# A change to a kernel

A Trainium2 kernel in Tile. Each change is traced through the code before it is run; then its result is given, and at the end why.

## The inputs

From the reference program:

~~~python
D_MODEL = 1024
BATCH = 1
SEQ = 512
DEPTH = 1
CHUNK = 64
QBLK = 128
MEM_LEN = 256
EPS = 1e-6
POOL_WIDTH = D_MODEL // 4
POOL_GROUPS = 4
POOL_GDIM = POOL_WIDTH // POOL_GROUPS
POOL_WINDOWS = (2, 4, 8, 16)
RWKV_WIDTH = D_MODEL // 4
RWKV_HEAD = 64
RWKV_HEADS = RWKV_WIDTH // RWKV_HEAD
D_DECAY_LORA = 64
D_AAA_LORA = 64
D_GATE_LORA = 128
RWKV_COLS = 3 * RWKV_WIDTH + D_DECAY_LORA + D_AAA_LORA + D_GATE_LORA
RWKV_SPLITS = tuple(int(i) for i in np.cumsum(
    [RWKV_WIDTH, RWKV_WIDTH, RWKV_WIDTH, D_DECAY_LORA, D_AAA_LORA]))
RWKV_GN_EPS = 64e-5
DIFF_WIDTH = D_MODEL // 2
DIFF_HEADS = 4
DIFF_VDIM = DIFF_WIDTH // DIFF_HEADS
DIFF_QK = DIFF_VDIM // 2
DIFF_COLS = 3 * DIFF_WIDTH
P_IN = POOL_WIDTH + RWKV_COLS + DIFF_COLS
XA_HEADS = 4
XA_HEAD = D_MODEL // XA_HEADS
D_FF = 2816
CONV_W = 3
kernel_name = "hybrid_pool_rwkv7_diffattn_streaming_encoder"
F32 = jnp.float32
~~~

The reference program's inputs, by name, type and shape:

~~~text
x: float32 [1, 512, 1024]
mem: float32 [1, 256, 1024]
mix_norm_g: float32 [1, 1024]
w_in: float32 [1, 1024, 2816]
pool_w: float32 [1, 4, 64, 64]
pool_scale: float32 [1, 256]
rwkv_mu: float32 [1, 1024]
rwkv_w0: float32 [1, 256]
rwkv_w2: float32 [1, 64, 256]
rwkv_a0: float32 [1, 256]
rwkv_a2: float32 [1, 64, 256]
rwkv_g2: float32 [1, 128, 256]
rwkv_k_k: float32 [1, 256]
rwkv_k_a: float32 [1, 256]
rwkv_r_k: float32 [1, 4, 64]
rwkv_ln_w: float32 [1, 256]
rwkv_ln_b: float32 [1, 256]
diff_q_norm: float32 [1, 2, 64]
diff_k_norm: float32 [1, 2, 64]
diff_lq1: float32 [1, 64]
diff_lk1: float32 [1, 64]
diff_lq2: float32 [1, 64]
diff_lk2: float32 [1, 64]
diff_subln: float32 [1, 128]
w_out: float32 [1, 1024, 1024]
xa_norm_g: float32 [1, 1024]
mem_norm_g: float32 [1, 1024]
xa_wq: float32 [1, 1024, 1024]
xa_wk: float32 [1, 1024, 1024]
xa_wv: float32 [1, 1024, 1024]
xa_wo: float32 [1, 1024, 1024]
xa_q_norm: float32 [1, 256]
xa_k_norm: float32 [1, 256]
ffn_norm_g: float32 [1, 1024]
ffn_w_up: float32 [1, 1024, 5632]
ffn_conv_w: float32 [1, 3, 2816]
ffn_conv_b: float32 [1, 2816]
ffn_w_down: float32 [1, 2816, 1024]
~~~

## The kernel

This version passes the check below. Parts that the changes do not touch are left out, as marked.

~~~python
import math
from contextlib import ExitStack
import numpy as np
import concourse.bass as bass
import concourse.tile as tile
from concourse import mybir
from concourse._compat import with_exitstack
F32 = mybir.dt.float32
F32R = mybir.dt.float32r
AF = mybir.ActivationFunctionType
ALU = mybir.AluOpType
AX = mybir.AxisListType
P = 128
S = 512
D = 1024
NK = D // P
M = 256
H = 4
C = 64
NC = S // C
FF = 2816
NF = FF // P
EPS = 1e-6
GN_EPS = 64e-5
CDEC = math.exp(-0.5)
LAMBDA_INIT = 0.8 - 0.6 * math.exp(0.0)
NEG = -1e30
_PCOLS = [("mix_norm_g", 8), ("xa_norm_g", 8), ("mem_norm_g", 8), ("ffn_norm_g", 8),
# ... lines 29 to 36 left out
NPC = _o
MC = {"pool_w": 0, "wa2": 256, "g2": 512, "lqk": 768}
NMC = 768 + 256
CC = {"ident": 0, "mask": 128, "bones": 256, "ones": 384, "cnt": 512, "invw": 544}
NCC = 546
# ... lines 42 to 46 left out
    c[:, 128:192] = j <= t
    c[:, 192:256] = j < t
    same = (p[:, None] // 64) == (p[None, :] // 64)
    c[:, 256:384] = same
    c[:, 384:512] = 1.0
    w = np.array([[2, 8], [4, 16]], np.float32)[p // 64]
    c[:, 512:544] = (1.0 / np.minimum(np.arange(16)[None, None, :] + 1, w[:, :, None])).reshape(P, 32)
    c[:, 544:546] = 1.0 / w
    kl = np.broadcast_to(np.arange(S)[None, :] - 384, (P, S))
    b = -np.abs(p[:, None] - kl).astype(np.float32)
    b[(kl >= 64) & (p[:, None] < 64)] = NEG
    return c, np.ascontiguousarray(b)
def _pack(inputs):
    I = {k: np.asarray(v) for k, v in inputs.items()}
    f = {k: v[0] for k, v in I.items()}
    cols = []
    for n, w in _PCOLS:
        cols.append(f[n].reshape(w, P).T)
    pvec = np.concatenate(cols, 1)
    z64 = np.zeros((64, 64), np.float32)
    pw = f["pool_w"]
    pool = [np.block([[pw[2 * i], z64], [z64, pw[2 * i + 1]]]) for i in range(2)]
    wa2 = np.concatenate([f["rwkv_w2"], f["rwkv_a2"]], 0)
    lqk = np.concatenate([f["diff_lq1"], f["diff_lk1"], f["diff_lq2"], f["diff_lk2"]])
    pmat = np.concatenate(pool + [wa2, f["rwkv_g2"], np.tile(lqk[None], (P, 1))], 1)
    def fgroup(w, c0, ko):
        g = w[:, c0:c0 + 256].reshape(-1, P, 256)[list(ko)].transpose(1, 0, 2)
        return [g[:, 0:4].reshape(P, 1024), g[:, 4:8].reshape(P, 1024)]
    def tgroup(w):
        g = w.reshape(-1, P, 512).transpose(1, 0, 2)
        return [g[:, 2 * i:2 * i + 2].reshape(P, 1024) for i in range(g.shape[1] // 2)]
    def fpair(w, c0, c1, ko):
        a, b = fgroup(w, c0, ko), fgroup(w, c1, ko)
        return [a[0], b[0], a[1], b[1]]
    std = tuple(range(8))
    u = []
    wi = f["w_in"]
    for c0 in (1024, 256, 512, 768):
        u += fgroup(wi, c0, std)
    qk = [np.concatenate([wi[:, 1280 + c:1536 + c], wi[:, 1792 + c:2048 + c]], 1) for c in (0, 256)]
    one = lambda us: [[x] for x in us]
    kv = []
    for w in ("xa_wk", "xa_wv"):
        for c0 in (0, 512):
            us = tgroup(f[w][:, c0:c0 + 512])
            kv += [us[0:2], us[2:4]]
    mix = {"A": one(tgroup(qk[0])), "V": one(tgroup(wi[:, 2304:2816])), "B": one(tgroup(qk[1])),
           "z": one(fgroup(wi, 0, std)),
           "K": kv,
           "w": one(fpair(f["w_out"], 0, 256, std) + fpair(f["w_out"], 512, 768, std))}
    for name in MIX:
        if name in mix:
            u += mix[name].pop(0)
    for w, ko in ((f["xa_wq"], std), (f["xa_wo"], std)):
        u += fpair(w, 0, 256, ko) + fpair(w, 512, 768, ko)
    for g in range(11):
        u += fpair(f["ffn_w_up"], g * 256, FF + g * 256, std)
    wd = f["ffn_w_down"].reshape(NF // 2, 2, P, 2, 512)
    wdown = np.stack([wd[:, 0, :, 0], wd[:, 0, :, 1], wd[:, 1, :, 1], wd[:, 1, :, 0]], 1)
    wpack = np.stack(u, 0)
    cst, bias = _consts()
    return {
        "xt": np.ascontiguousarray(I["x"][0].T),
        "memt": np.ascontiguousarray(I["mem"][0].T),
        "wp": np.ascontiguousarray(wpack),
        "wd": np.ascontiguousarray(wdown),
        "pvec": np.ascontiguousarray(pvec),
        "pmat": np.ascontiguousarray(pmat),
        "cst": cst,
        "bias": bias,
    }
WCFG = (3, 4, 5, 5, 2)
TB = {"xh": 8, "xl": 9, "d": 16, "r": 18, "t": 5, "b": 5, "p": 4, "kv": 8}
WARM = 8
XS, LAG = 4, 3
MIX = ("iiiAAiiAAiiViVVVtjztqsyuzsjsyjsoajcBBoamconBpucjpmmBucmuccqKssccsgKsqkkososoKseogKkfsq1Ken"
       "ossoKfsxensofooxfxxfKk2fnefxKwxfxwwwwxwww1H2QQQQRSQST1RT2STSQQQRSOTOSTORO21TOSOTSTXOOXXXXX"
       "XXN")
class _Weights:
    def __init__(self, tc, pool, wp, ahead, nraw, nhi, nlo, parts=1):
        self.tc, self.nc, self.pool, self.wp = tc, tc.nc, pool, wp
        self.ahead, self.nraw, self.nhi, self.nlo, self.parts = ahead, nraw, nhi, nlo, parts
        self.n = wp.shape[0]
        self.next = self.used = 0
        self.got = {}
    def load(self):
        nc, m = self.nc, 1024 // self.parts
        i, j = divmod(self.next, self.parts)
        with self.tc.high_priority():
            raw = self.pool.tile([P, m], F32, name=f"wr{i}_{j}", tag="wraw", bufs=self.nraw)
            hi = self.pool.tile([P, m], F32R, name=f"wh{i}_{j}", tag="whi", bufs=self.nhi)
            lo = self.pool.tile([P, m], F32R, name=f"wl{i}_{j}", tag="wlo", bufs=self.nlo)
            dma = nc.sync.dma_start(raw, self.wp[i, :, j * m:(j + 1) * m]).ins
            nc.scalar.activation(hi, raw, AF.Copy)
            nc.vector.tensor_tensor(lo, raw, hi.bitcast(F32), ALU.subtract)
        self.got.setdefault(i, []).append((hi, lo))
        self.next += 1
        return dma
    def ensure(self, upto):
        while self.next < (min(upto, self.n - 1) + 1) * self.parts:
            self.load()
    def get(self, width):
        i = self.used
        self.used += 1
        self.ensure(i + self.ahead)
        return [(h[:, c:c + width], l[:, c:c + width]) for h, l in self.got.pop(i)
                for c in range(0, h.shape[1], width)]
@with_exitstack
def trunk_body(ctx: ExitStack, tc: tile.TileContext, A):
    nc = tc.nc
    xt, memt, out = A["xt"], A["memt"], A["out"]
    cp = ctx.enter_context(tc.tile_pool(name="cp", bufs=1))
    keep = ctx.enter_context(tc.tile_pool(name="keep", bufs=1))
    sbx = ExitStack()
    sb = sbx.enter_context(tc.tile_pool(name="sb", bufs=1))
    pp = ctx.enter_context(tc.tile_pool(name="pp", bufs=1, space=bass.MemoryType.PSUM))
    cnt = [0]
    def slot(tag, bufs, shape=(P, 512), dt=F32, nm=None):
        cnt[0] += 1
        pool = keep if tag in ("d", "t", "r", "rb") else sb
        return pool.tile(list(shape), dt, name=f"{nm or tag}_{cnt[0]}", tag=tag, bufs=bufs)
    def xh(dt=F32R, shape=(P, 512)):
        return slot("xh", TB["xh"], shape, dt)
    def xl(dt=F32R, shape=(P, 512)):
        return slot("xl", TB["xl"], shape, dt)
    def dsl(dt=F32, shape=(P, 512)):
        return slot("d", TB["d"], shape, dt)
    def rs(dt=F32, shape=(P, 512)):
        return slot("r", TB["r"], shape, dt)
    def ts(dt=F32, shape=(P, 512)):
        return slot("t", TB["t"], shape, dt)
    def bs(dt=F32, shape=(P, 1024)):
        return slot("b", TB["b"], shape, dt)
    def pslot(dt=F32R, shape=(P, 512)):
        return slot("p", TB["p"], shape, dt)
    def kvs(dt=F32, shape=(P, 512)):
        return slot("kv", TB["kv"], shape, dt)
    def small(role, shape, bufs=4):
        return slot("s_" + role, bufs, shape)
    def ps(tag, nm=None):
        cnt[0] += 1
        if tag in ("a0", "a1"):
            return pp.tile([P, 512], F32, name=f"{nm or 'ps'}_{cnt[0]}", tag=tag, bufs=1)
        return pp.tile([P, 512], F32, name=f"{nm or 'ps'}_{cnt[0]}", tag=tag, bufs=2)
    def pr(nm=None):
        return ps("pr", nm)
    def pd(nm=None):
        return ps("pd", nm)
    pre_el = []
    V, G, ACT, PE = nc.vector, nc.gpsimd, nc.scalar, nc.tensor
    mm = PE.matmul
    wz = sb.tile([P, 512], mybir.dt.bfloat16, name="wz")
    G.memset(wz, 0.0)
    pt = ps("pr", "warm")
    for _ in range(WARM):
        mm(pt, wz[:, 0:P], wz, start=True, stop=True)
    W = _Weights(tc, keep, A["wp"], *WCFG)
    pv = cp.tile([P, NPC], F32, name="pv")
    cs = cp.tile([P, NCC], F32, name="cs")
    pm = sb.tile([P, NMC], F32, name="pm")
    def pcol(n, i=0):
        return pv[:, PC[n] + i:PC[n] + i + 1]
    pre_sig = nc.scalar.preload_act_table_set("sigmoid_and_others")
    def after(ins, earlier):
        tc.add_manual_dep(ins, earlier.name, mybir.DependencyInfo(
            mybir.DependencyClass.NoSync, mybir.DependencyReason.DATA), reason="table order")
    xraw, xn, order = [], [], []
    for k in range(NK):
        with tc.high_priority():
            t = rs()
            order.append(nc.sync.dma_start(t, xt[k * P:(k + 1) * P, :]).ins)
        xraw.append(t)
        if k == 0:
            with tc.high_priority():
                order.append(nc.sync.dma_start(pv, A["pvec"]).ins)
        if k in (0, 2, 4, 6):
            order.append(W.load())
    for _ in range(2):
        order.append(W.load())
    with tc.high_priority():
        order.append(nc.sync.dma_start(cs, A["cst"]).ins)
    for _ in range(2):
        order.append(W.load())
    with tc.high_priority():
        order.append(nc.sync.dma_start(pm, A["pmat"]).ins)
    for a, b in zip(order, order[1:]):
        after(b, a)
    def cc(n, w=P):
        return cs[:, CC[n]:CC[n] + w]
    ident, ones = cc("ident"), cc("ones")
    mhalf = cp.tile([P, 8], F32, name="mhalf")
    G.memset(mhalf, -0.5)
    epst = cp.tile([P, 2], F32, name="epst")
    G.memset(epst[:, 0:1], EPS)
    G.memset(epst[:, 1:2], GN_EPS)
    def split(src, dhi, dlo, scale=None):
        if scale is None:
            ins = ACT.activation(dhi, src, AF.Copy)
            V.tensor_tensor(dlo, src, dhi.bitcast(F32), ALU.subtract)
        else:
            ins = ACT.activation(dhi, src, AF.Copy, scale=scale)
            V.scalar_tensor_tensor(dlo, src, scale, dhi.bitcast(F32), ALU.mult, ALU.subtract)
        return ins.ins
    sig_ins, el_ins = [], []
    def act_sg(*a, **k):
        sig_ins.append(ACT.activation(*a, **k).ins)
    def act_el(*a, **k):
        with tc.issue_after(pre_el[0]):
            el_ins.append(ACT.activation(*a, **k).ins)
    def mm3(out, lh, ll, rh, rl, start, stop):
        mm(out, lh, rh, start=start, stop=False)
        mm(out, lh, rl, start=False, stop=False)
        mm(out, ll, rh, start=False, stop=stop)
    def funit(pts, acts, ks, first, last):
        w = W.get(256)
        n = len(ks)
        order = ([(c, j) for c in range(2) for j in range(n)] if last
                 else [(c, j) for j in range(n) for c in range(2)])
        for c, j in order:
            ah, al = acts[ks[j]]
            sl = slice(c * P, (c + 1) * P)
            mm3(pts[c][:, 0:ah.shape[1]], w[j][0][:, sl], w[j][1][:, sl], ah, al,
                first and j == 0, last and j == n - 1)
    def fgroup(acts, evac, tags):
        pts = [ps(t) for t in tags]
        ks = range(8)
        funit(pts, acts, ks[0:4], True, False)
        funit(pts, acts, ks[4:8], False, True)
        for c in range(2):
            evac(c, pts[c])
    def tgroup(acts, nt, evac):
        pts = []
        def step(u):
            if u == 0:
                pts.extend(ps(t) for t in ("a0", "a1", "b", "b"))
            w = W.get(512)
            order = ([(t, j) for t in range(nt) for j in range(2)] if u == 3
                     else [(t, j) for j in range(2) for t in range(nt)])
            for t, j in order:
                k = 2 * u + j
                ah, al = acts[k]
                sl = slice(t * P, (t + 1) * P)
                mm3(pts[t], ah[:, sl], al[:, sl], w[j][0], w[j][1], k == 0, k == 7)
            if u == 3:
                for t in range(nt):
                    evac(t, pts[t])
        return [lambda u=u: step(u) for u in range(4)]
    def sumsq(tiles, n, alloc, eng=V, behind=()):
        tot = None
        for k, t in enumerate(tiles):
            sq = alloc(F32, (P, n))
            ins = ACT.activation(sq, t, AF.Square).ins
            if behind:
                after(ins, behind[k])
            if tot is None:
                tot = sq
            else:
                eng.tensor_tensor(tot, tot, sq, ALU.add)
        return tot
    def colsum(tot, n, tag="pr"):
        pt = ps(tag, "colsum")
        for i in range(n // P):
            mm(pt[:, 2 * i:2 * i + 2], tot[:, i * P:(i + 1) * P], ones[:, 0:2],
               start=True, stop=True)
        return pt.rearrange("p (i two) -> p i two", two=2)[:, 0:n // P, 0]
    def rstd_cols(tot, n, nm, tag="pr"):
        nt = n // P
        ms = cp.tile([P, nt], F32, name=f"{nm}_ms")
        V.tensor_scalar(ms, colsum(tot, n, tag), 1.0 / D, EPS, ALU.mult, ALU.add)
        r = cp.tile([P, nt], F32, name=f"{nm}_rstd")
        G.tensor_tensor(r, ms, mhalf[:, 0:nt], ALU.pow)
        return r
    def bcast_cols(r, n, dst):
        nt = n // P
        pt = pr("bc")
        dg = kvs(F32, (P, nt, P))
        V.tensor_tensor(dg, ident.unsqueeze(1).to_broadcast([P, nt, P]),
                        r.unsqueeze(2).to_broadcast([P, nt, P]), ALU.mult)
        mm(pt[:, 0:n], ones, dg.rearrange("p t q -> p (t q)"), start=True, stop=True)
        ACT.activation(dst, pt[:, 0:n], AF.Copy)
    his = []
    for k in range(NK):
        hi, lo = xh(), xl()
        his.append(split(xraw[k], hi, lo, pcol("mix_norm_g", k)))
        xn.append((hi, lo))
    his = [his[min(k + LAG, NK - 1)] for k in range(NK)]
    xtot, xtot2 = sumsq(xraw[0:XS], S, rs, V, his[0:XS]), sumsq(xraw[XS:], S, rs, V, his[XS:])
    V.tensor_tensor(xtot, xtot, xtot2, ALU.add)
    with tc.high_priority():
# ... lines 336 to 338 left out
    rs2 = cp.tile([P, 4], F32, name="rs2")
    V.scalar_tensor_tensor(rs2, rstd_x, 1.0 / 64, rstd_x, ALU.mult, ALU.mult)
    mu1 = cp.tile([P, 8], F32, name="mu1")
    V.tensor_scalar(mu1, pv[:, PC["rwkv_mu"]:PC["rwkv_mu"] + 8], -1.0, 1.0, ALU.mult, ALU.add)
    def shiftmix(pt, mi, dst):
        zb = kvs()
        V.tensor_tensor(zb, pt, rbx, ALU.mult)
        ACT.activation(dst, zb, AF.Copy, scale=mu1[:, mi:mi + 1])
        V.scalar_tensor_tensor(dst[:, 1:S], zb[:, 0:S - 1], pcol("rwkv_mu", mi), dst[:, 1:S],
                               ALU.mult, ALU.add)
    def r3(a):
        return a.rearrange("p (c t) -> p c t", t=C)
    RA = [bs(F32, (P, NC, 128)) for _ in range(2)]
    VT = [rs() for _ in range(2)]
    KB = [bs(F32, (P, NC, 128)) for _ in range(2)]
    zr, zk = [None, None], [None, None]
    lora = {}
    def ev_lora(c, pt):
        t = rs()
        shiftmix(pt, 6 + c, t)
        if c == 0:
            act_sg(t[0:64], t[0:64], AF.Tanh)
            lora["wa"] = t
        else:
            sg = rs()
            act_sg(sg, t, AF.Sigmoid)
            lora["g"] = sg
    def ev_r(c, pt):
        zr[c] = rs()
        shiftmix(pt, c, zr[c])
    fgroup(xn, ev_lora, ("a0", "a1"))
    fgroup(xn, ev_r, ("b", "b"))
    pcum, pinv, av = [], [], []
    pend = cp.tile([P, 2, NC], F32, name="pend")
    wa2 = pm[:, MC["wa2"]:MC["wa2"] + 256]
    for p in range(2):
        cl = slice(p * P, (p + 1) * P)
        pt = pr("ua")
        mm(pt, wa2[64:128, cl], lora["wa"][64:128], start=True, stop=True)
        a = rs()
        act_sg(a, pt, AF.Sigmoid, bias=pcol("rwkv_a0", p))
# ... lines 380 to 384 left out
    for p in range(2):
        cl = slice(p * P, (p + 1) * P)
        pt = pr("uw")
        mm(pt, wa2[0:64, cl], lora["wa"][0:64], start=True, stop=True)
        s = kvs()
        act_sg(s, pt, AF.Sigmoid, bias=pcol("rwkv_w0", p))
# ... lines 391 to 405 left out
    def ev_k(c, pt):
        zk[c] = rs()
        shiftmix(pt, 2 + c, zk[c])
    def ev_v(c, pt):
        shiftmix(pt, 4 + c, VT[c])
    fgroup(xn, ev_k, ("pd", "pd"))
    fgroup(xn, ev_v, ("a0", "a1"))
    def tr_rows(dst, q, src):
        pt = pd("tr")
        pv4 = pt.rearrange("p (c h t) -> p c h t", c=2, h=2)
        n = dst.shape[0]
        for c in range(2):
            for p in range(2):
                PE.transpose(pv4[0:n, c, p, :], src(p, 2 * q + c), ident)
        ACT.activation(dst.rearrange("p c h t -> p (c h t)"), pt[0:n], AF.Copy)
    AV = [rs(F32, (P, 2, H, 64)) for _ in range(4)]
    def v_tr():
        for q in range(4):
            tr_rows(AV[q][64:128], q, lambda p, cg: VT[p][:, cg * C:(cg + 1) * C])
# ... lines 425 to 428 left out
        pt = pr("kkn")
# ... lines 430 to 449 left out
        pt = pr("bonus")
        mm(pt, bo, rk, start=True, stop=True)
# ... lines 452 to 455 left out
    TR, TA = [], ([], [])
    BK = []
# ... lines 458 to 480 left out
    RT = [rs() for _ in range(2)]
    for p in range(2):
        ACT.activation(r3(RT[p]), RA[p][:, :, 0:64], AF.Copy)
    def trv(c, p):
        return TR[c // 2][:, 2 * (c % 2) + p]
    def tav(c, h):
        return TA[h % 2][c // 4][:, c % 4, h // 2, :]
    W0 = []
    for q in range(4):
        pt = pr("W0")
# ... lines 491 to 504 left out
    def inv_start():
        NT = bs(F32, (64, 32, 32))
        for q2 in range(2):
            for hh in range(2):
                for q in range(2):
                    o = q * 32
                    dst = NT[o:o + 32, :, 16 * q2 + hh:16 * q2 + 16:2].rearrange("p t s -> p s t")
                    src = TA[hh][q2].rearrange("p c h t -> p (c h) t")[o:o + 32, :, o:o + 32]
                    if q == 0:
                        G.tensor_copy(dst, src)
                    else:
                        ACT.activation(dst, src, AF.Copy)
        Mi = inv["M"] = bs(F32, (64, 32, 32))
        V.transpose(Mi.rearrange("p t j -> p (t j)"), NT.rearrange("p t s -> p (t s)"))
        inv["tmp"] = bs(F32, (64, 32, 32))
    def inv_rows(lo, hi):
        Mi, tmp = inv["M"], inv["tmp"]
        for j in range(lo, hi):
            n = 31 - j
            a0 = Mi[:, j + 1:32, j:j + 1].to_broadcast([64, n, j])
            a1 = Mi[:, j:j + 1, 0:j].to_broadcast([64, n, j])
            o = tmp[:, 0:n, 0:j]
            V.tensor_tensor(o, a0, a1, ALU.mult)
            V.tensor_tensor(Mi[:, j + 1:32, 0:j], Mi[:, j + 1:32, 0:j], o, ALU.add)
    Y, X1 = [], []
# ... lines 530 to 544 left out
    def ev_qk(which):
        def f(t, pt):
# ... lines 547 to 549 left out
            o3 = o.rearrange("p (g e) -> p g e", e=64)
            sq = ts()
            ACT.activation(sq, o, AF.Square)
            ms = small("ms", (P, 8))
# ... lines 554 to 562 left out
    def ev_v2(t, pt):
        hi, lo = dsl(F32R), dsl(F32R)
        split(pt, hi, lo, rstd_x[:, t:t + 1])
        vd.append((hi, lo))
    bias = slot("bias", 1)
    after(nc.sync.dma_start(bias, A["bias"]).ins, order[-1])
    lam = cp.tile([P, 1], F32, name="lam")
    l2 = cp.tile([P, 2], F32, name="lam2")
# ... lines 571 to 577 left out
    gq = cp.tile([P, 8], F32, name="gq")
# ... lines 579 to 582 left out
    qz = [[sb.tile([P, 512], F32R, name=f"qz{c}{i}", tag=f"qz{c}{i}", bufs=1) for i in range(2)]
# ... lines 584 to 587 left out
    def qk_t(h):
        hp, hl = h // 2, h % 2
        qk = None
        for w, gcol in ((0, gq[:, 4 + h:5 + h]), (1, pcol("diff_k_norm"))):
            pt = pd("qkT")
            for t in range(4):
                c0 = 256 * w + hl * P
                PE.transpose(pt[:, t * P:(t + 1) * P], qkn[hp, t][:, c0:c0 + P], ident)
            if w:
                hi, lo = dsl(F32R), dsl(F32R)
                split(pt, hi, lo, gcol)
                qk = (hi, lo)
            else:
                for c in range(2):
                    rows = slice(64 * c, 64 * c + 64)
                    split(pt[rows], qz[c][0][rows], qz[c][1][rows], gcol[rows])
        return qk
    po, sc0 = {}, {}
    def diff_s(h, i):
# ... lines 607 to 610 left out
        for c in range(2):
            st = pr("S") if h == 0 else ps("b", "S")
            qs = slice(i * P, (i + 1) * P)
            mm3(st[:, 0:n], qz[c][0][:, qs], qz[c][1][:, qs], qk[0][:, 0:n], qk[1][:, 0:n], True, True)
            s = ts()
            V.tensor_tensor_reduce(s[:, 0:n], st[:, 0:n], bias[:, 384 - P * i:S],
                                   -(0.25 ** (h + 1)), 3e38, ALU.add, ALU.min, nmx[:, c:c + 1])
# ... lines 618 to 623 left out
        if i >= 2:
            ACT.activation(sc[1][:, 0:n], sc[1][:, 0:n], AF.Copy, scale=rz[:, 1:2])
        else:
            V.tensor_scalar(sc[1][:, 0:n], sc[1][:, 0:n], rz[:, 1:2], None, ALU.mult)
        V.scalar_tensor_tensor(sc[0][:, 0:n], sc[0][:, 0:n], rz[:, 0:1], sc[1][:, 0:n],
                               ALU.mult, ALU.subtract)
        sc0[h, i] = sc[0]
    def diff_o(h, pair, keys):
        if h not in po:
            po[h] = pd("o") if h == 0 else pr("o")
        pt, m, cols = pd("pT"), 0, []
        for b in keys:
            qs = [i for i in pair if i >= b]
# ... lines 637 to 641 left out
        split(pt[:, 0:m], ph[:, 0:m], pl[:, 0:m])
        hs = slice(h * P, (h + 1) * P)
        for b, c, q0, n in cols:
            mm3(po[h][:, q0:q0 + n], vd[b][0][:, hs], vd[b][1][:, hs], ph[:, c:c + n], pl[:, c:c + n],
                b == 0, b == pair[1])
    def diff_norm(h):
        y, iv = (slot("y", 1) if h == 0 else dsl()), ts()
        ACT.activation(iv, po[h], AF.Square)
        pt = pd("ss") if h < 2 else pr("ss")
        mm(pt, ones, iv, start=True, stop=True)
        iv = ts()
        act_el(iv, pt, AF.Ln, scale=1.0 / P, bias=epst[:, 0:1])
        act_el(iv, iv, AF.Exp, scale=-0.5)
        V.scalar_tensor_tensor(y, po[h], gq[:, 1:2], iv, ALU.mult, ALU.mult)
        ydf.append(y)
    TX, U0, ATs = [], [], []
    def tx(i):
        if i == 0:
            TX.append(bs(F32, (64, 32, 32)))
        pt = pr("TX")
        p3 = pt.rearrange("p (s t) -> p s t", t=32)
        for s in range(16):
            g = 16 * i + s
            mm(p3[32:64, s, :], tav(g // 4, g % 4)[0:32, 32:64], X1[0][0:32, g, :],
               start=True, stop=True)
        ACT.activation(TX[0][32:64, 16 * i:16 * i + 16, :], p3[32:64], AF.Copy)
    def y12(i):
        pt = pr("Y12")
        p3 = pt.rearrange("p (s t) -> p s t", t=32)
        for s in range(16):
            g = 16 * i + s
            mm(p3[0:32, s, :], TX[0][32:64, g, :], Y[i][32:64, s, 32:64], start=True, stop=True)
        ACT.activation(Y[i][0:32, :, 32:64], p3[0:32], AF.Copy)
    def u0(q):
        pt = pr("U0")
        p4 = pt.rearrange("p (c h v) -> p c h v", c=2, h=4)
        for c in range(2):
            for h in range(H):
                s = (2 * q + c) * 4 + h
                mm(p4[0:64, c, h, :], Y[s // 16][:, s % 16, :], W0[q][:, c, h, :],
                   start=True, stop=True)
        if q % 2 == 0:
            U0.append(bs(F32, (64, 4, H, 64)))
        ACT.activation(U0[-1][:, (2 * q) % 4:(2 * q) % 4 + 2], p4[0:64], AF.Copy)
    def at(q):
        if q == 0:
            ATs.append(sb.tile([P, 2 * NC * 64 + 64], F32, name="at", tag="at", bufs=1))
            G.memset(ATs[0][:, 2 * NC * 64:], 0.0)
        pt = pr("AT")
# ... lines 691 to 700 left out
    def z_pool(i):
        if i == 0:
            zpt.extend(ps("b") for _ in range(2))
            funit(zpt, xn, range(0, 4), True, False)
            return
        funit(zpt, xn, range(4, 8), False, True)
        for pt in zpt:
            u = slot("zp", 2)
            V.tensor_tensor(u, pt, rbx, ALU.mult)
            zp.append(u)
    mn, mtot = [], []
    rsm = cp.tile([P, 2], F32, name="rsm")
    rm = {}
    def mem_split(k):
        t = mraw[k]
        hi, lo = xh(F32R, (P, 2, M)), xh(F32R, (P, 2, M))
        for a in range(2):
            split(t[:, a], hi[:, a], lo[:, a], pcol("mem_norm_g", 2 * k + a))
            mn.append((hi[:, a], lo[:, a]))
    def mem_stats(k):
        if k == 4:
            rm[0] = rstd_cols(mtot[0], M, "m", "pd")
            V.scalar_tensor_tensor(rsm, rm[0], 1.0 / M, rm[0], ALU.mult, ALU.mult)
            return
        sq = ts(F32, (P, 2, M))
        ACT.activation(sq, mraw[k], AF.Square)
        if k == 0:
            mtot.append(slot("mtot", 1, (P, M)))
            G.tensor_tensor(mtot[0], sq[:, 0], sq[:, 1], ALU.add)
        else:
            G.tensor_tensor(mtot[0], mtot[0], sq[:, 0], ALU.add)
            G.tensor_tensor(mtot[0], mtot[0], sq[:, 1], ALU.add)
    Shs = []
    cpair = cc("bones")
    def sview(c):
        return Shs[(c - 1) // 4][:, (c - 1) % 4]
    yT = []
    def chunk(c):
# ... lines 739 to 743 left out
        U = AV[q][0:64, cl]
        if c == 0:
            V.tensor_copy(U, U0[0][:, 0])
        else:
            pt = pr("U")
            for p in range(2):
# ... lines 750 to 754 left out
        if c < NC - 1:
# ... lines 756 to 764 left out
            if c == 0:
                V.tensor_tensor(sview(1), p3, dk, ALU.mult)
            else:
                sd = slot("sd", 2, (P, 2, P))
                V.tensor_tensor(sd, p3, sview(c), ALU.add)
# ... lines 770 to 787 left out
        pt = pr("gnm")
# ... lines 789 to 793 left out
        pt = pr("gnv")
        mm(pt, cc("bones"), sq, start=True, stop=True)
        iv = rs()
        act_el(iv, pt, AF.Ln, scale=1.0 / 64, bias=epst[:, 1:2])
        act_el(iv, iv, AF.Exp, scale=-0.5)
        V.tensor_tensor(yc, yc, iv, ALU.mult)
        ACT.activation(yc, yc, AF.Identity, scale=pcol("rwkv_ln_w", p), bias=pcol("rwkv_ln_b", p))
        V.tensor_tensor(yc, yc, bonus[p], ALU.add)
        pt = pr("gate")
        mm(pt, pm[:, MC["g2"] + p * P:MC["g2"] + (p + 1) * P], lora["g"], start=True, stop=True)
        V.tensor_tensor(yc, yc, pt, ALU.mult)
        yrw.append(yc)
    ypl = []
    def win(dst, src, d, rows=slice(0, P)):
        G.tensor_tensor(dst[rows, d:S], src[rows, d:S], src[rows, 0:S - d], ALU.add)
        G.tensor_copy(dst[rows, 0:d], src[rows, 0:d])
    def pool_half(i):
        u = zp[i]
        up = slice(64, P)
        b0, b1 = kvs(), kvs()
        if i == 0:
            win(b0, u, 1)
            win(b1, b0, 2, up)
            G.tensor_copy(b0[up], b1[up])
        else:
            win(b0, u, 1)
            win(b1, b0, 2)
            win(b0, b1, 4)
            win(b1, b0, 8, up)
            G.tensor_copy(b0[up], b1[up])
        t16 = small("t16", (P, 16), 2)
        G.tensor_tensor(t16, b0[:, 0:16], cs[:, CC["cnt"] + 16 * i:CC["cnt"] + 16 * i + 16],
                        ALU.mult)
        V.scalar_tensor_tensor(b1, b0, cs[:, CC["invw"] + i:CC["invw"] + i + 1], u,
                               ALU.mult, ALU.subtract)
        G.tensor_tensor(b1[:, 0:16], t16, u[:, 0:16], ALU.subtract)
        pt = pd("pool")
        mm(pt, pm[:, i * P:(i + 1) * P], b1, start=True, stop=True)
        ACT.activation(u, pt, AF.Copy, scale=pcol("pool_scale", i))
        ypl.append(u)
    mpt = []
    def mgroup(i, tags):
        if i % 2 == 0:
            mpt[:] = [ps(t, "kv") for t in tags]
        for u in range(2):
            w = W.get(512)
            last = i % 2 and u
            for t, j in ([(t, j) for t in range(2) for j in range(2)] if last
                         else [(t, j) for j in range(2) for t in range(2)]):
                k = 4 * (i % 2) + 2 * u + j
                ah, al = mn[k]
                sl = slice(t * P, (t + 1) * P)
                mm3(mpt[t], ah[:, sl], al[:, sl], w[j][0], w[j][1], k == 0, k == 7)
    KTr, Vr, kr = [], [], {}
    def k_rows(i):
        mgroup(i, ("a0", "a1"))
        if i % 2:
            kt = [kvs() for _ in range(2)]
            for t in range(2):
                ACT.activation(kt[t], mpt[t], AF.Copy)
            for h in (i - 1, i):
                kr[h] = [x[:, (h % 2) * M:(h % 2 + 1) * M] for x in kt]
    def k_norm(h):
        k, kq = kr[h], kvs(F32, (P, 2, M))
        ss, r = small("kss", (P, 2)), small("kr", (P, 2))
        for t in range(2):
            ACT.activation(kq[:, t], k[t], AF.Square, accum_out=ss[:, t:t + 1])
        V.tensor_tensor(ss, ss, rsm, ALU.mult)
        V.tensor_scalar(ss, ss, EPS, None, ALU.add)
        G.tensor_tensor(r, ss, mhalf[:, 0:2], ALU.pow)
        V.tensor_tensor(r, r, rm[0], ALU.mult)
        for t in range(2):
            V.tensor_scalar(k[t], k[t], r[:, t:t + 1], None, ALU.mult)
    def k_t(h):
        k = kr.pop(h)
        pt = pd("kT")
        p4 = pt.rearrange("p (j m) -> p j m", j=2)
        for t in range(2):
            for j in range(2):
                PE.transpose(p4[:, j, t * P:(t + 1) * P], k[t][:, j * P:(j + 1) * P], ident)
        kt = xl(F32, (P, 2, M))
        for j in range(2):
            ACT.activation(kt[:, j], p4[:, j], AF.Copy, scale=pcol("xa_k_norm", j))
        KTr.append(kt)
    def v_rows(i):
        mgroup(i, ("a0", "a1"))
        if i % 2:
            v = [xl(F32, (P, 2, M)) for _ in range(2)]
            for t in range(2):
                for h in range(2):
                    ACT.activation(v[h][:, t], mpt[t][:, h * M:(h + 1) * M], AF.Copy,
                                   scale=rm[0][:, t:t + 1])
            Vr.extend(v)
    steps = {
        "i": [inv_start] + [lambda a=a: inv_rows(a, a + 5) for a in range(1, 31, 5)] + [inv_end],
        "A": tgroup(xn, 4, ev_qk(0)), "V": tgroup(xn, 4, ev_v2), "B": tgroup(xn, 4, ev_qk(1)),
        "t": [lambda i=i: tx(i) for i in range(2)], "y": [lambda i=i: y12(i) for i in range(2)],
        "u": [lambda q=q: u0(q) for q in range(4)], "a": [lambda q=q: at(q) for q in range(2)],
        "z": [lambda i=i: z_pool(i) for i in range(2)],
        "m": [lambda k=k: mem_split(k) for k in range(4)],
        "j": [lambda k=k: mem_stats(k) for k in range(5)],
        "c": [lambda c=c: chunk(c) for c in range(NC)],
        "g": [lambda p=p: group_norm(p) for p in range(2)],
        "p": [lambda i=i: pool_half(i) for i in range(2)],
        "K": [lambda h=h: k_rows(h) for h in range(H)] + [lambda h=h: v_rows(h) for h in range(H)],
        "k": [lambda h=h: k_norm(h) for h in range(H)],
        "e": [lambda h=h: k_t(h) for h in range(H)],
        "q": [lambda h=h: qks.update({h: qk_t(h)}) for h in range(H)],
        "s": [lambda h=h, i=i: diff_s(h, i) for h in range(H) for i in range(4)],
        "o": [lambda h=h, b=b: diff_o(h, *b) for h in range(H) for b in (((0, 1), (0, 1)), ((2, 3), (0, 1)), ((2, 3), (2, 3)))],
        "n": [lambda h=h: diff_norm(h) for h in range(H)],
        "f": [lambda k=k: feat(k) for k in range(8)],
    }
    feats = {}
    def feat(k):
        y = ypl[k] if k < 2 else yrw[k - 2] if k < 4 else ydf[k - 4]
        hi, lo = rs(F32R), rs(F32R)
        split(y, hi, lo)
        feats[k] = (hi, lo)
    def fpair_steps(acts, evac):
        pts = []
        def step(u):
            if u == 0:
                pts.extend(ps(t) for t in ("a0", "a1", "b", "b"))
            g = 2 * (u % 2)
            funit(pts[g:g + 2], acts, range(4 * (u // 2), 4 * (u // 2) + 4), u < 2, u >= 2)
            if u >= 2:
                for c in (g, g + 1):
                    evac(c, pts[c])
        return [lambda u=u: step(u) for u in range(4)]
    h1, h1n, xres = {}, {}, {}
    def x_load(k):
        xres[k] = ts()
        nc.scalar.dma_start(xres[k], xt[k * P:(k + 1) * P, :])
    def ev_h1(base):
        def f(c, pt):
            k = base + c
            t = xh(F32)
            V.tensor_tensor(t, pt, xres[k], ALU.add)
            hi, lo = dsl(F32R), dsl(F32R)
            split(t, hi, lo, pcol("xa_norm_g", k))
            h1[k] = t
            h1n[k] = (hi, lo)
        return f
    rs21 = cp.tile([P, 4], F32, name="rs21")
    gx = cp.tile([P, 2], F32, name="gx")
    G.tensor_scalar(gx, pv[:, PC["xa_q_norm"]:PC["xa_q_norm"] + 2], 1.0 / 16, None, ALU.mult)
    r1 = {}
    def h1_stats():
        r1[0] = rstd_cols(sumsq([h1[k] for k in range(8)], S, ts), S, "h1")
        V.scalar_tensor_tensor(rs21, r1[0], 1.0 / M, r1[0], ALU.mult, ALU.mult)
    on, KT, Vm, qs, qr = {}, {}, {}, {}, {}
    def k_split(h):
        kt = bs(F32R, (P, 2, 2, M))
        split(KTr[h], kt[:, 0], kt[:, 1])
        KT[h] = (kt[:, 0], kt[:, 1])
    def v_split(h):
        hi, lo = rs(F32R, (P, 2, M)), rs(F32R, (P, 2, M))
        split(Vr[h], hi, lo)
        Vm[h] = (hi, lo)
    def ev_q(base):
        def f(c, pt):
            hi, lo = rs(F32R), rs(F32R)
            split(pt, hi, lo, gx[:, c % 2:c % 2 + 1])
            sq = ts()
            ACT.activation(sq, pt, AF.Square)
            qs[base + c] = (hi, lo, sq)
        return f
    def q_stats(h):
        s0, s1 = qs[2 * h][2], qs[2 * h + 1][2]
        V.tensor_tensor(s0, s0, s1, ALU.add)
        ms = small("qms", (P, 4))
        V.tensor_tensor(ms, colsum(s0, S), rs21, ALU.mult)
        r = small("qr", (P, 4))
        V.tensor_scalar(ms, ms, EPS, None, ALU.add)
        G.tensor_tensor(r, ms, mhalf[:, 0:4], ALU.pow)
        V.tensor_tensor(r, r, r1[0], ALU.mult)
        qr[h] = r
    ptx, ex = {}, {}
    def cross_s(h, tp):
        r, qq, (kh, kl) = qr[h], (qs[2 * h], qs[2 * h + 1]), KT[h]
        pt = pr("Sx")
        p3 = pt.rearrange("p (t m) -> p t m", t=2)
        for t in range(2):
            sl = slice((2 * tp + t) * P, (2 * tp + t + 1) * P)
            for j in range(2):
                mm3(p3[:, t, :], qq[j][0][:, sl], qq[j][1][:, sl], kh[:, j], kl[:, j],
                    j == 0, j == 1)
        mx, Z, rz = small("nmx", (P, 2)), small("Z", (P, 2)), small("rz", (P, 2))
        V.tensor_reduce(mx, p3, AX.X, ALU.max)
        V.scalar_tensor_tensor(mx, mx, -1.0, r[:, 2 * tp:2 * tp + 2], ALU.mult, ALU.mult)
        e = ts(F32, (P, 2, M))
        for t in range(2):
            act_el(e[:, t], p3[:, t, :], AF.Exp, scale=r[:, 2 * tp + t:2 * tp + t + 1],
# ... lines 988 to 992 left out
    def cross_t(h, tp):
        if tp == 0:
            pa = pslot if h % 2 == 0 else kvs
            ptx[h] = [pa(F32R), pa(F32R)], [pa(F32R), pa(F32R)]
        e = ex.pop((h, tp))
        pt = pd("pTx")
        p4 = pt.rearrange("p (b t q) -> p b t q", b=2, t=2)
        for t in range(2):
            for b in range(2):
                PE.transpose(p4[:, b, t, :], e[:, t, b * P:(b + 1) * P], ident)
        ob = pt.rearrange("p (b q) -> p b q", b=2)
        sl = slice(2 * tp * P, (2 * tp + 2) * P)
        for b in range(2):
            split(ob[:, b], ptx[h][0][b][:, sl], ptx[h][1][b][:, sl])
    def cross_o(h, j):
        pt = pd("ox")
        for b in range(2):
            vh, vl = Vm[h]
            sl = slice(j * P, (j + 1) * P)
            mm3(pt, vh[:, b, sl], vl[:, b, sl], ptx[h][0][b], ptx[h][1][b], b == 0, b == 1)
        hi, lo = (xl(), xl()) if h < 2 else (dsl(F32R), dsl(F32R))
        split(pt, hi, lo)
        on[2 * h + j] = (hi, lo)
    h2, h2n = {}, {}
    def ev_h2(base):
        def f(c, pt):
            k = base + c
            t = dsl()
            V.tensor_tensor(t, pt, h1[k], ALU.add)
            hi, lo = rs(F32R), rs(F32R)
            split(t, hi, lo, pcol("ffn_norm_g", k))
            h2[k] = t
            h2n[k] = (hi, lo)
        return f
    rb2 = slot("rb", 1)
    def h2_stats():
        bcast_cols(rstd_cols(sumsq([h2[k] for k in range(8)], S, ts), S, "h2"), S, rb2)
    steps.update({
        "w": fpair_steps(feats, ev_h1(0)) + fpair_steps(feats, ev_h1(4)),
# ... lines 1032 to 1042 left out
    })
    for name in MIX:
        steps[name].pop(0)()
    assert not any(steps.values())
# ... lines 1047 to 1050 left out
    s2 = ctx.enter_context(tc.tile_pool(name="s2", bufs=1, reuse_waits="tile"))
    NG = NF // 2
    def t2(tag, bufs, shape, dt=F32):
        cnt[0] += 1
        return s2.tile(list(shape), dt, name=f"{tag}_{cnt[0]}", tag=tag, bufs=bufs)
    def ma(shape=(P, 4, 256), dt=F32R):
        return t2("ma", 18, shape, dt)
    op1, op2, raw2, ob = {}, {}, {}, []
    def operands(g, even):
# ... lines 1060 to 1066 left out
        if g < NG - 2:
# ... lines 1068 to 1070 left out
            op1[g] = [(hi[:, i], lo[:, i]) for i in range(4)]
        else:
            hs, ls = [dsl(F32R, (P, 2, 256)) for _ in range(2)], [dsl(F32R, (P, 2, 256)) for _ in range(2)]
            split(a11, hs[0][:, 0], ls[0][:, 0])
# ... lines 1075 to 1083 left out
    BLK = {"11": 0, "12": 1, "22": 2, "21": 3}
    NEED = {1: ("11",), 6: ("11", "12", "22"), 7: ("12", "22"), 5: (), 2: ("21",), 4: ("21",), 3: ("22",)}
    wr, wt, wx, nxt = {}, {}, {}, {"load": 0, "prep": 0}
    def wring(tag, bufs, dt=F32):
        cnt[0] += 1
        return keep.tile([P, 512], dt, name=f"{tag}d_{cnt[0]}", tag=tag, bufs=bufs)
    def wload(n):
        p, k = seq[n]
        for b in NEED[p]:
            key = (n >= len(seq1), k, b)
            if key not in wr:
                wr[key] = wring("wraw", WCFG[1]) if b in ("11", "21") else rs()
                nc.sync.dma_start(wr[key], wd[k, BLK[b]])
    def wprep(n):
        p, k = seq[n]
        R = lambda b: wr[n >= len(seq1), k, b]
# ... lines 1100 to 1106 left out
        elif p == 2:
# ... lines 1108 to 1111 left out
            op2[k] = [(hi[:, i], lo[:, i]) for i in range(3)]
        src = {1: lambda: R("11"), 6: lambda: wt[2, k], 7: lambda: wt[3, k], 5: lambda: wt[1, k],
               2: lambda: R("21"), 4: lambda: wt[2, k], 3: lambda: R("22")}[p]()
        hi, lo = wring("whi", WCFG[2], F32R), wring("wlo", WCFG[3], F32R)
        split(src, hi, lo)
        wx[n] = (hi, lo)
    def wahead(n):
        with tc.high_priority():
            while nxt["prep"] <= min(n, len(seq) - 1):
                while nxt["load"] <= min(nxt["prep"] + 5, len(seq) - 1):
                    wload(nxt["load"])
                    nxt["load"] += 1
                wprep(nxt["prep"])
                nxt["prep"] += 1
    h2T = {}
    def up_group(g):
        pa, pb = [ps("a0"), ps("a1")], [ps("b"), ps("b")]
        funit(pa, h2n, range(0, 4), True, False)
        funit(pb, h2n, range(0, 4), True, False)
        funit(pa, h2n, range(4, 8), False, True)
        if g == NG - 1:
            wahead(3)
        funit(pb, h2n, range(4, 8), False, True)
        cw = lambda tap, i: pv[:, PC["ffn_conv_w"] + 22 * tap + i:PC["ffn_conv_w"] + 22 * tap + i + 1]
        av, bv = {}, {}
        def read(src, dst, c):
            dst[c] = ts()
            V.tensor_tensor(dst[c], src[c], rb2, ALU.mult)
        def gated(c):
            i = 2 * g + c
            a, ca = av[c], ts()
            ACT.activation(ca, a, AF.Identity, scale=cw(2, i), bias=pcol("ffn_conv_b", i))
            V.scalar_tensor_tensor(ca[:, 1:S], a[:, 0:S - 1], cw(1, i), ca[:, 1:S], ALU.mult, ALU.add)
            V.scalar_tensor_tensor(ca[:, 2:S], a[:, 0:S - 2], cw(0, i), ca[:, 2:S], ALU.mult, ALU.add)
            ACT.activation(ca, ca, AF.Gelu)
            if c not in bv:
                read(pb, bv, c)
            if c == 0:
                V.tensor_tensor(bv[c], bv[c], ca, ALU.mult)
            else:
                raw2[g] = t2("raw2", NG, (P, 3, 256))
                V.tensor_tensor(raw2[g][:, 0:2].rearrange("p a t -> p (a t)"), bv[c], ca, ALU.mult)
        def rest():
            for c in range(2):
                if c not in av:
                    read(pa, av, c)
                gated(c)
            operands(g, bv[0])
        if g == NG - 1:
            for src, dst in ((pa, av), (pb, bv)):
                for c in range(2):
                    read(src, dst, c)
            return rest
        rest()
        if g < 8:
            t, l = g % 4, g // 4
            pt = pd("hT")
            for k in range(4):
                PE.transpose(pt[:, k * P:(k + 1) * P], h2[4 * l + k][:, t * P:(t + 1) * P], ident)
            h2T[t, l] = dsl()
            ACT.activation(h2T[t, l], pt, AF.Copy)
    for g in range(NG):
        rest = up_group(g)
    X = {1: [ps("pr") for _ in range(2)], 6: [ps("pd") for _ in range(2)],
         7: [ps("a0"), ps("a1")], 5: [ps("b") for _ in range(2)]}
    X[2], X[4], X[3] = X[1], X[7], X[5]
    OPN = {1: (op1, 0), 5: (op1, 1), 6: (op1, 2), 7: (op1, 3), 2: (op2, 0), 4: (op2, 1), 3: (op2, 2)}
    def product(n, tt):
        p, k = seq[n]
        ops, i = OPN[p]
        ah, al = (x[:, tt * P:(tt + 1) * P] for x in ops[k][i])
        wh, wl = wx[n]
        onto = n >= len(seq1)
        for j, (l, r) in enumerate(((ah, wh), (ah, wl), (al, wh))):
            mm(X[p][tt], l, r, start=not onto and k == 0 and j == 0, stop=k == NG - 1 and j == 2,
               skip_group_check=onto)
    def store(i, l, tt, src, other):
        o = ts()
        V.tensor_tensor(o, src, other, ALU.add)
        nc.sync.dma_start(out[(2 * i + tt) * P:(2 * i + tt + 1) * P, l * 512:(l + 1) * 512], o)
    u2 = p5 = None
    for n, (p, k) in enumerate(seq):
        wahead(n + 3)
        if n == 6:
            rest()
        last = k == NG - 1
        if p == 4 and k >= NG - 2:
            if last:
                for tt in range(2):
                    for m in (n - 1, n):
                        product(m, tt)
                    store(1, 0, tt, X[4][tt], h2T[2 + tt, 0])
            continue
        for tt in range(2):
            product(n, tt)
        if p == 4 and k == 3:
            for tt in range(2):
                store(1, 1, tt, p5[:, tt], h2T[2 + tt, 1])
        if not last:
            continue
        if p == 6:
            u2 = ma((P, 2, 512), F32)
            for tt in range(2):
                ACT.activation(u2[:, tt], X[1][tt], AF.Copy)
                V.tensor_tensor(u2[:, tt], X[6][tt], u2[:, tt], ALU.add)
        elif p == 7:
            for tt in range(2):
                V.tensor_tensor(X[7][tt], X[7][tt], u2[:, tt], ALU.add)
        elif p == 5:
            p5 = ma((P, 2, 512), F32)
            for tt in range(2):
                ACT.activation(p5[:, tt], X[5][tt], AF.Copy)
                V.tensor_tensor(X[5][tt], X[5][tt], u2[:, tt], ALU.add)
            for tt in range(2):
                V.tensor_tensor(p5[:, tt], X[7][tt], p5[:, tt], ALU.add)
        elif p == 2:
            for tt in range(2):
                store(0, 0, tt, X[2][tt], h2T[tt, 0])
        elif p == 3:
            for tt in range(2):
                store(0, 1, tt, X[3][tt], h2T[tt, 1])
def kernel(**inputs):
    import concourse.bacc as bacc
    from concourse.bass_utils import run_bass_kernel_spmd
    arrays = _pack(inputs)
    nc = bacc.Bacc("TRN2", target_bir_lowering=False, num_devices=1, dynamic_dma_scratch_size=512)
    A, feed = {}, {}
    for n, a in arrays.items():
        feed[f"in_{n}_dram"] = a
        A[n] = nc.dram_tensor(f"in_{n}_dram", a.shape, F32, kind="ExternalInput").ap()
    A["out"] = nc.dram_tensor("out_0_dram", (S, D), F32, kind="ExternalOutput").ap()
    with tile.TileContext(nc, schedule_with_timeline_sim=True) as tc:
        trunk_body(tc, A)
    r = run_bass_kernel_spmd(nc, [feed], core_ids=[0])
    return np.ascontiguousarray(r.results[0]["out_0_dram"])[None]
~~~

## The check

Each version is built for the chip and then run in the instruction-level simulator with its race detector on. The run must end, and the outputs must be finite and agree with the reference within bounds. A version can fail by a data race, a semaphore race, a deadlock, NaN or inf, wrong values, a read of memory that it has not written, or a refusal by the build. The simulator fills memory that was never written with NaN and refuses most reads of bytes that still belong to an earlier tile. Tile gives a tile its slot at its first write; tiles of one tag take their slots in the order in which the code first writes them, while other ready work may be reordered; a deadlock over slots is found when the kernel is built.

## Change 1, to the kernel above

~~~diff
--- before.py
+++ after.py
@@ -119,8 +119,8 @@
 TB = {"xh": 8, "xl": 9, "d": 16, "r": 18, "t": 5, "b": 5, "p": 4, "kv": 8}
 WARM = 8
 XS, LAG = 4, 3
-MIX = ("iiiAAiiAAiiViVVVtjztqsyuzsjsyjsoajcBBoamconBpucjpmmBucmuccqKssccsgKsqkkososoKseogKkfsq1Ken"
-       "ossoKfsxensofooxfxxfKk2fnefxKwxfxwwwwxwww1H2QQQQRSQST1RT2STSQQQRSOTOSTORO21TOSOTSTXOOXXXXX"
+MIX = ("iiiAAiiAAiiViVVVtjztqsyuzsjsyjsoajcBBoamconBpucjpmmBucmuccqKKkkssccsgeesqosoKsoKsogkkfsq1e"
+       "eKnossoKfsxnsofooxfxx2KffnfxwxfxwKwwwxwww1H2QQQQRSQST1RT2STSQQQRSOTOSTORO21TOSOTSTXOOXXXXX"
        "XXN")
 class _Weights:
     def __init__(self, tc, pool, wp, ahead, nraw, nhi, nlo, parts=1):
@@ -210,7 +210,7 @@
     def after(ins, earlier):
         tc.add_manual_dep(ins, earlier.name, mybir.DependencyInfo(
             mybir.DependencyClass.NoSync, mybir.DependencyReason.DATA), reason="table order")
-    xraw, xn, order = [], [], []
+    xraw, xn, order = [], [], [W.load()]
     for k in range(NK):
         with tc.high_priority():
             t = rs()
@@ -219,7 +219,7 @@
         if k == 0:
             with tc.high_priority():
                 order.append(nc.sync.dma_start(pv, A["pvec"]).ins)
-        if k in (0, 2, 4, 6):
+        if k in (2, 4, 6):
             order.append(W.load())
     for _ in range(2):
         order.append(W.load())
@@ -866,7 +866,7 @@
             V.tensor_scalar(k[t], k[t], r[:, t:t + 1], None, ALU.mult)
     def k_t(h):
         k = kr.pop(h)
-        pt = pd("kT")
+        pt = ps(("a0", "a1")[h % 2], "kT")
         p4 = pt.rearrange("p (j m) -> p j m", j=2)
         for t in range(2):
             for j in range(2):
@@ -876,7 +876,7 @@
             ACT.activation(kt[:, j], p4[:, j], AF.Copy, scale=pcol("xa_k_norm", j))
         KTr.append(kt)
     def v_rows(i):
-        mgroup(i, ("a0", "a1"))
+        mgroup(i, ("a0", "a1") if i < 2 else ("pd", "pd"))
         if i % 2:
             v = [xl(F32, (P, 2, M)) for _ in range(2)]
             for t in range(2):
@@ -1185,10 +1185,13 @@
         for j, (l, r) in enumerate(((ah, wh), (ah, wl), (al, wh))):
             mm(X[p][tt], l, r, start=not onto and k == 0 and j == 0, stop=k == NG - 1 and j == 2,
                skip_group_check=onto)
-    def store(i, l, tt, src, other):
-        o = ts()
-        V.tensor_tensor(o, src, other, ALU.add)
-        nc.sync.dma_start(out[(2 * i + tt) * P:(2 * i + tt + 1) * P, l * 512:(l + 1) * 512], o)
+    def store(i, l, tt, src, other, parts=1):
+        o, n = ts(), 512 // parts
+        for j in range(parts):
+            sl = slice(j * n, (j + 1) * n)
+            V.tensor_tensor(o[:, sl], src[:, sl], other[:, sl], ALU.add)
+            (nc.sync if j == 0 else nc.scalar).dma_start(
+                out[(2 * i + tt) * P:(2 * i + tt + 1) * P, l * 512 + j * n:l * 512 + (j + 1) * n], o[:, sl])
     u2 = p5 = None
     for n, (p, k) in enumerate(seq):
         wahead(n + 3)
~~~

### Trace

1. Hunks in order.
 - `MIX`: from `qK` onward, the `K`, `k`, `e`, `f` and `2` steps move. This touches tags kv, xl, xh, r, the PSUM tags a0, a1 and pd, and the weight packing.
 - `order = [W.load()]` and `if k in (2, 4, 6)`: the first half-unit of weights is loaded before x tile 0.
 - `k_t`: PSUM tag pd becomes a0 for even h and a1 for odd h.
 - `v_rows`: i = 2, 3 use pd, pd instead of a0, a1.
 - `store`: gains `parts=1`, with slices and a choice of queue.

2. Are the step counts still right for `pop(0)` and `assert not any(steps.values())`? The prefix up to `cmuccq` is unchanged. For the rest, old against new:
 - K: 8 and 8 (new: KK, K, K, then K, K, K, K on the second line).
 - k: 4 and 4 (kk, kk). e: 4 and 4 (ee, e, e).
 - s: 12 and 12. o: 9 and 9. n: 3 and 3. f: 8 and 8. x: 8 and 8. w: 8 and 8. q: 2 and 2. g: 2 and 2.
 - `1` and `2` keep their counts. No list runs dry or is left over.

3. Do the packed weights follow the new order? `_pack` walks the same `MIX` with `u += mix[name].pop(0)`. Each K owns two units, and `mgroup` calls `W.get(512)` twice. Each w owns one unit, and `funit` calls `W.get(256)` once. Host and kernel stay aligned for K6, w0, w1, K7, w2.

4. Preamble loads: old 4+2+2 = 8, new 1+3+2+2 = 8. `W`, `after` and `wp` exist before the new call. With `parts` 2, load 0 is unit 0 half 0, as before. The wraw ring has 4 slots and whi has 5. Loads 0 to 4 get hi slots. Loads 5 and 6 sit in raw slots until unit 0's matmuls run, load 7 until unit 1's. Those matmuls need only x and pv, whose DMAs follow load 0 in the chain, and no DMA in the chain needs a ninth raw slot. No circular wait arises. The chain still ends with pm, so `order[-1]` for bias is unchanged.

5. Does each k and e find its data? K0 and K1 use `mn[0..7]`, and all four m steps are in the prefix. K1 sets `kr[0]` and `kr[1]`; then kk normalises both. `rm[0]` and `rsm` come from the fifth j, also in the prefix. Then `ee` runs k_t(0) and k_t(1). Next K2, K3, kk, and e, e around the line break. `KTr` is appended in order 0, 1, 2, 3. `kr.pop(h)` follows k_norm(h) every time.

6. Could k_t take a0 or a1 while an open `mgroup` holds it? Openings are K0-K1, K2-K3 and K4-K5. The e steps fall after K1 (ee) and after K3 (`1e` and `eK`), so none is inside a pair. k_t(0) waits for K1's evacuation of a0, and K2 waits for k_t's ACT reads. Each transpose group uses one full bank of 512 fp32 words. The Trainium skill's PSUM page says a start clears bits and not data, so four separate transposes in one bank keep their values.

7. K6 opens two pd banks and K7 closes them; pd has two slots. Between them stand `ffnfxwxfxw`. feat and x take no PSUM. `diff_norm(3)` takes `pr("ss")` because h is not below 2. w0 takes a0, a1, b, b. Nothing between needs pd, so no deadlock. The two open groups are in different banks. Had K6-K7 stayed on a0 and a1, w0 would have blocked; the new tags avoid it. w0's a0 and a1 are free after K5.

8. xh ring of 8: the mem tiles fill all 8 until K6, and four of them until K7. `ev_h1` writes `xh(F32)` first in w2 (`u >= 2`). The tail is w0, x, f, x, w1, K7, w2. The weights of K7 wait in the ring behind w1, and w1 needs only feats 0 to 3 and the b banks. K7 therefore precedes the first xh demand. That closes the sharpest candidate for a deadlock.

9. xl ring of 9: the xn lows are released after z and B, both in the prefix. New first writes are KTr0 to KTr3, then Vr0 to Vr3, 8 in all. These fit without a k_split. Before the first O the set held is the same as before, since the `1` and `2` steps in the tail are unmoved. kv: previously K3 could come while kt of heads 0 and 1 was still held; now only two kt tiles are live beside one kq. The kv use of chunk and group_norm is partly left out, but the ee after g release kt with no need of later kv tiles.

10. feat order: f0 after `kk`, f1 after K5, f2, f3, then `2`, K6, f4, f5, n3, f6, w0, f7. f4 to f7 read `ydf[0..3]`; n0 to n2 are done before f4, and n3 precedes f6. w2 follows f7. The body of `2` is in left-out lines; the helpers printed fit v_split(h), which would need Vr[0] from K5, and two K's on the second line precede it. In tag r, 16 feat tiles plus 2 make 18 of 18, the same total as before. If `2` is that helper, swapping it with f4 makes neither wait on the other's data, though f4's tiles of tag r now take their slots after its tiles.

11. s against o: s9 comes after q3; o4 uses s5 and s6; o5 uses s7 and s8; o7 uses s9 and s10; o8 uses s11 and s12; o10 uses s13 and s14. The relative order of s, o, q and n is the old one. In tag t, x, s and n keep their relative order too: four xres plus one slot for `iv`, the first `iv` being released by the matmul before the second is written.

12. `store`: no printed call passes `parts`, so n = 512, j = 0, slice 0:512 and `nc.sync`. `p5[:, tt][:, sl]` is a [128, 512] view, and the output columns are `l * 512` to `l * 512 + 512`. The writes are identical to the old ones.

13. Weighing: no pool grows, no operand changes memory kind, and every moved read follows its writer. The riskiest new access is K7 after w0 and w1, with its pd banks and the xh ring. It is closed by `if u >= 2` in `fpair_steps` and by `pr("ss")` for h = 3. The forecast is a pass, with slight doubt for slot use in left-out lines.

Verdict before the run: it passes the check (chance of passing: 90 in 100).

### Result

The version passed the check. It also gave the right result on a Trainium2 chip.

## Why change 1 passed

A near version deadlocked:

~~~text
DeadlockException: Deadlock detected!
Tile kT_477_2801 (needed by I-2802, InstMatmult from kernel.py::873) is waiting for a slot of tag 'a0' of pool 'pp' (bufs=1); all of that tag's slots are held by kv_454_2685.
Tile kT_479_2809 (needed by I-2810, InstMatmult from kernel.py::873) is waiting for a slot of tag 'a1' of pool 'pp' (bufs=1); all of that tag's slots are held by kv_455_2686.
Tile wh36_1_2862 (needed by I-2865, InstActivation from kernel.py::140) is waiting for a slot of tag 'whi' of pool 'keep' (bufs=5); all of that tag's slots are held by wh34_0_2712, wh34_1_2718, wh35_0_2832, wh35_1_2838, wh36_0_2856.
[cut]
~~~

From that version to this one:

~~~diff
--- before.py
+++ after.py
@@ -120,6 +120,6 @@
 WARM = 8
 XS, LAG = 4, 3
-MIX = ("iiiAAiiAAiiViVVVtjztqsyuzsjsyjsoajcBBoamconBpucjpmmBucmuccqKssccsgKsqkkosoeesoKsogKkkfsq1K"
-       "nosseeoKfsxnsofooxfxxKK2ffnfxwxfxwwwwxwww1H2QQQQRSQST1RT2STSQQQRSOTOSTORO21TOSOTSTXOOXXXXX"
+MIX = ("iiiAAiiAAiiViVVVtjztqsyuzsjsyjsoajcBBoamconBpucjpmmBucmuccqKKkkssccsgeesqosoKsoKsogkkfsq1e"
+       "eKnossoKfsxnsofooxfxx2KffnfxwxfxwKwwwxwww1H2QQQQRSQST1RT2STSQQQRSOTOSTORO21TOSOTSTXOOXXXXX"
        "XXN")
 class _Weights:
@@ -211,5 +211,5 @@
         tc.add_manual_dep(ins, earlier.name, mybir.DependencyInfo(
             mybir.DependencyClass.NoSync, mybir.DependencyReason.DATA), reason="table order")
-    xraw, xn, order = [], [], []
+    xraw, xn, order = [], [], [W.load()]
     for k in range(NK):
         with tc.high_priority():
@@ -220,5 +220,5 @@
             with tc.high_priority():
                 order.append(nc.sync.dma_start(pv, A["pvec"]).ins)
-        if k in (0, 2, 4, 6):
+        if k in (2, 4, 6):
             order.append(W.load())
     for _ in range(2):
@@ -877,5 +877,5 @@
         KTr.append(kt)
     def v_rows(i):
-        mgroup(i, ("a0", "a1"))
+        mgroup(i, ("a0", "a1") if i < 2 else ("pd", "pd"))
         if i % 2:
             v = [xl(F32, (P, 2, M)) for _ in range(2)]
@@ -1186,8 +1186,11 @@
             mm(X[p][tt], l, r, start=not onto and k == 0 and j == 0, stop=k == NG - 1 and j == 2,
                skip_group_check=onto)
-    def store(i, l, tt, src, other):
-        o = ts()
-        V.tensor_tensor(o, src, other, ALU.add)
-        nc.sync.dma_start(out[(2 * i + tt) * P:(2 * i + tt + 1) * P, l * 512:(l + 1) * 512], o)
+    def store(i, l, tt, src, other, parts=1):
+        o, n = ts(), 512 // parts
+        for j in range(parts):
+            sl = slice(j * n, (j + 1) * n)
+            V.tensor_tensor(o[:, sl], src[:, sl], other[:, sl], ALU.add)
+            (nc.sync if j == 0 else nc.scalar).dma_start(
+                out[(2 * i + tt) * P:(2 * i + tt + 1) * P, l * 512 + j * n:l * 512 + (j + 1) * n], o[:, sl])
     u2 = p5 = None
     for n, (p, k) in enumerate(seq):
~~~

The easiest place to break is `k_t`, which now takes `ps(("a0", "a1")[h % 2], "kT")`. Each of those tags has one slot. `mgroup` opens both at an even K, and `k_rows` or `v_rows` evacuates them only at the next odd K. An `e` between the two needs a slot that is not released until the later K has been evacuated. For K4 and K5 that evacuation writes `Vr` tiles of tag xl, whose first writes come in code order behind those of the `KTr` tiles that the waiting `e` steps fill, so the wait closes into a circle.

The near version has the same `k_t` tags. Its `MIX` runs `q1K`, then `nosseeoK`: K4 opens the V accumulators `kv_454_2685` and `kv_455_2686`, both `e` steps follow, and K5 comes last. The message names exactly these: `kT_477_2801` waits for a0 and `kT_479_2809` for a1. The stuck `whi` line is likely a consequence.

Here `MIX` reads `q1e`, then `eKnossoK`. The last two transposes stand after K3 and before K4, and `gees` puts the first two after K1, so no pair is open around an `e`.

A similar wait for a slot would return at K6 and K7, which now straddle w0, a user of a0 and a1. `("a0", "a1") if i < 2 else ("pd", "pd")` avoids it; the only PSUM step besides w0 and w1 there, `diff_norm(3)`, uses `pr("ss")`.

The rule, slots assigned at first write in code order per tag, comes from the statement of Tile under the check; the message agrees, since it names a waiting tile together with the matmul that needs it.

The trace in hindsight. The forecast was right. Step 6 decided it: it lists the openings K0-K1, K2-K3 and K4-K5 and finds no `e` inside a pair, which is the very condition the near version breaks. Step 7 closes the same question for K6-K7 against w0. The step counts recount correctly, and the s, o and q indices of step 11 hold when counted from 1. Step 10 rests on a guess that `2` is a `v_split`, since the step table's entries are left out, and step 9's kv argument passes over partly hidden users. The pass settles both doubts for slot use, and the chip run gave the right result.

To carry over. When a step is moved to a PSUM tag with one slot, or the interleaving string is reordered, list every open-to-evacuate interval on that tag and check that no other user's first write falls inside it.
